# A change to a kernel

A Trainium2 kernel in raw Bass. Each change is traced through the code before it is run; then its result is given, and at the end why.

## The inputs

From the reference program:

~~~python
D_MODEL = 1024
BATCH = 1
SEQ = 512
DEPTH = 2
DEC_BATCH = 8
DEC_SEQ = 4
PAST_LEN = 4096
PAGE_SIZE = 128
MIX_WIDTH = D_MODEL
HG_HEADS = 4
HG_DK = MIX_WIDTH // 2 // HG_HEADS
HG_DV = HG_DK
RT_HEADS = 4
RT_DK = MIX_WIDTH // 2 // RT_HEADS
RT_DV = RT_DK
HG_W = HG_HEADS * HG_DK
RT_W = RT_HEADS * RT_DK
PROJ_COLS = 4 * HG_W + 4 * RT_W
SPLITS = [HG_W, 2 * HG_W, 3 * HG_W, 4 * HG_W, 4 * HG_W + RT_W, 4 * HG_W + 2 * RT_W, 4 * HG_W + 3 * RT_W]
N_META = 16
CHUNK = 64
CONV_W = 3
D_FF = 2816
ROPE_BASE = 10000.0
LN_EPS = 1e-5
F_EPS = 1e-6
ALPHA = (2 * DEPTH) ** 0.25
BETA = (8 * DEPTH) ** -0.25
kernel_name = 'hymba_hgrn2_retention_convffn_step'
_drawn_inputs = setup_inputs
def setup_inputs(seed: int = 0) -> dict:
    key = jax.random.key(seed)
    ks = jax.random.split(key, 24)
    f32 = jnp.float32
    def nrm(k, shape, s):
        return jax.random.normal(k, shape, f32) * s
    col_scale = jnp.concatenate([jnp.ones((2 * HG_W,), f32), jnp.full((HG_W,), BETA, f32), jnp.ones((HG_W,), f32),
                                 jnp.ones((2 * RT_W,), f32), jnp.full((RT_W,), BETA, f32), jnp.ones((RT_W,), f32)])
    return {
        'x_prompt': nrm(ks[0], (BATCH, SEQ, D_MODEL), 1.0),
        'x_sample': nrm(ks[1], (DEC_BATCH, DEC_SEQ, D_MODEL), 1.0),
        'state_hgrn': nrm(ks[2], (DEPTH, DEC_BATCH, HG_HEADS, HG_DK, HG_DV), 0.5),
        'state_ret': nrm(ks[3], (DEPTH, DEC_BATCH, RT_HEADS, RT_DK, RT_DV), 1.0),
        'state_conv': nrm(ks[4], (DEPTH, DEC_BATCH, CONV_W - 1, D_FF), 1.0),
        'meta_tokens': nrm(ks[5], (N_META, D_MODEL), 1.0),
        'emb_ln_g': 1.0 + nrm(ks[6], (D_MODEL,), 0.02),
        'emb_ln_b': nrm(ks[7], (D_MODEL,), 0.02),
        'lb_logits': nrm(ks[8], (DEPTH, HG_W), 0.5),
        'w_in': nrm(ks[9], (DEPTH, D_MODEL, PROJ_COLS), D_MODEL ** -0.5) * col_scale,
        'hg_norm_g': 1.0 + nrm(ks[10], (DEPTH, HG_W), 0.02),
        'rt_gn_g': 1.0 + nrm(ks[11], (DEPTH, RT_W), 0.02),
        'rt_gn_b': nrm(ks[12], (DEPTH, RT_W), 0.02),
        'w_o': nrm(ks[13], (DEPTH, MIX_WIDTH, D_MODEL), MIX_WIDTH ** -0.5 * BETA),
        'ln1_g': 1.0 + nrm(ks[14], (DEPTH, D_MODEL), 0.02),
        'ln1_b': nrm(ks[15], (DEPTH, D_MODEL), 0.02),
        'w_a': nrm(ks[16], (DEPTH, D_MODEL, D_FF), D_MODEL ** -0.5),
        'w_b': nrm(ks[17], (DEPTH, D_MODEL, D_FF), D_MODEL ** -0.5),
        'conv_w': nrm(ks[18], (DEPTH, CONV_W, D_FF), CONV_W ** -0.5),
        'conv_b': nrm(ks[19], (DEPTH, D_FF), 0.02),
        'w_down': nrm(ks[20], (DEPTH, D_FF, D_MODEL), D_FF ** -0.5 * BETA),
        'ln2_g': 1.0 + nrm(ks[21], (DEPTH, D_MODEL), 0.02),
        'ln2_b': nrm(ks[22], (DEPTH, D_MODEL), 0.02),
    }
def setup_inputs(seed=0):
    import zlib
    import numpy as np
    out = dict(_drawn_inputs(seed))
    spreads = {}
    factors = {'hg_norm_g': 8.0, 'rt_gn_g': 8.0, 'rt_gn_b': 8.0, 'conv_b': 8.0}
    for name, (base, spread) in spreads.items():
        noise = np.random.default_rng([zlib.crc32(name.encode()), seed]).standard_normal(out[name].shape)
        drawn = base * np.exp(spread * noise) if base else spread * noise
        out[name] = __import__('jax').numpy.asarray(drawn.astype(out[name].dtype))
    for name, factor in factors.items():
        out[name] = (out[name] * factor).astype(out[name].dtype)
    return out
~~~

## The kernel

This version passes the check below. Parts that the changes do not touch are left out, as marked.

~~~python
from contextlib import ExitStack
import concourse.bass as bass
import numpy as np
from concourse import mybir
F32 = mybir.dt.float32
F16 = mybir.dt.float16
ALU = mybir.AluOpType
ACT = mybir.ActivationFunctionType
P = 128
D_MODEL = 1024
DEPTH = 2
SEQ = 512
# ... lines 13 to 16 left out
HEADS = 4
# ... lines 18 to 22 left out
TP = N_META + SEQ
TS = DEC_BATCH * DEC_SEQ
T = TP + TS
HALF = T // 2
# ... lines 27 to 33 left out
C = 48
NC = TP // C
# ... lines 36 to 40 left out
CLAMP = -44.0
# ... lines 42 to 124 left out
def hybrid_decoder_step(nc, x_prompt, x_sample, state_hgrn, state_ret, state_conv, meta_tokens, emb_ln_g, emb_ln_b,
# ... lines 126 to 145 left out
    with ExitStack() as ctx:
        def sb(name, shape, dt=F32):
            return ctx.enter_context(nc.sbuf_tensor(name, shape, dt))
        def sem(name):
            return ctx.enter_context(nc.semaphore(name))
        tab = sb("tab", [P, n_const])
        X = sb("X", [P, KT, T])
# ... lines 153 to 160 left out
        KV = sb("KV", [P, NC, NA, C])
        Fb, T1, T2, T3, B, Q, QS, QD, KE, E, V, G = (
            sb(n, [P, T + 2]) for n in ("Fb", "T1", "T2", "T3", "B", "Q", "QS", "QD", "KE", "E", "V", "G"))
# ... lines 164 to 167 left out
        KTOK, VTOK, SC = part(NC * P), part(NC * P), part(NC * P)
        S0, SN = part(DEC_BATCH * P), part(DEC_BATCH * P)
        PTR = part(RT_OFF[-1] + TAIL)
        SQ, R, TO = part(T), part(T), part(T)
# ... lines 172 to 176 left out
        S1, S2, SQT, MU, MSQ, VAR, RSTD, MR = B, Q, E, T1, T2, T3, QS, QD
        AX, CX = (T1, T2), (T3, Fb)
# ... lines 179 to 201 left out
        OT = ctx.enter_context(nc.psum_tensor("OT", [P, 2, 512], F32))
        SCR = ctx.enter_context(nc.psum_tensor("SCR", [P, 2, 512], F32))
        consts_in, params_in, x_in = sem("consts_in"), sem("params_in"), sem("x_in")
        stage_full = [sem(f"stage_full{s}") for s in range(2)]
        w_hi = [sem(f"w_hi{s}") for s in range(2)]
        w_lo = [sem(f"w_lo{s}") for s in range(2)]
        half_used = sem("half_used")
        acc_full = sem("acc_full")
        acc_read = [sem(f"acc_read{s}") for s in range(2)]
        scr_full = sem("scr_full")
        scr_read = [sem(f"scr_read{s}") for s in range(2)]
        ot_full, ot_read = sem("ot_full"), sem("ot_read")
        params_ready, lb_max, lb_exp = sem("params_ready"), sem("lb_max"), sem("lb_exp")
        kv_zero = sem("kv_zero")
        y_ready, sq_ready, sq_used, sums_ready = sem("y_ready"), sem("sq_ready"), sem("sq_used"), sem("sums_ready")
        mu_ready, var_ready, rstd_ready, mr_ready = sem("mu_ready"), sem("var_ready"), sem("rstd_ready"), sem("mr_ready")
# ... lines 218 to 225 stand in the diff
        o_copied, oc_ready, hsq_ready, hr_ready = sem("o_copied"), sem("oc_ready"), sem("hsq_ready"), sem("hr_ready")
        to_ready, oh_ready, ol_ready = sem("to_ready"), sem("oh_ready"), sem("ol_ready")
        cin_in, cst_ready, a_ready, conv_ready, gelu_ready = (
            sem("cin_in"), sem("cst_ready"), sem("a_ready"), sem("conv_ready"), sem("gelu_ready"))
        ht_ready, hh_ready, h_ready, cso_ready, cso_stored = (
            sem("ht_ready"), sem("hh_ready"), sem("h_ready"), sem("cso_ready"), sem("cso_stored"))
        out_ready, out_stored = sem("out_ready"), sem("out_stored")
# ... lines 233 to 236 left out
        def scr_hg(l, p):
            return Scratch(base(l), SCR_LN, tuple(p * n for n in SCR_HG))
# ... lines 239 to 251 left out
        def _(sp):
# ... lines 253 to 259 left out
            def load(s, j, halves_):
                sp.wait_ge(w_lo[s], 1 + j)
                for dst, src in halves_:
                    sp.dma_start(dst, src).then_inc(stage_full[s], 16)
# ... lines 264 to 294 left out
        def _(pool):
# ... lines 296 to 298 left out
            def move(ready, out, src, done):
                pool.wait_ge(params_ready, 1)
                pool.wait_ge(*ready)
                pool.dma_start(out, src).then_inc(done, 16)
# ... lines 303 to 313 left out
            with pool.Fori(0, DEPTH) as l:
                norm_middle(2 * l)
                move((acc_full, 1 + l * TILES), CIN, cin_v[ds(l * 2 * DEC_BATCH, 2 * DEC_BATCH), :], cin_in)
                with pool.Fori(0, HEADS) as p:
                    head_states(l, p, 0, s0_hg_v, sn_hg_v, fin_hg_v, SC[:, (NC - 1) * P:NC * P])
# ... lines 319 to 328 left out
        def _(pe):
# ... lines 330 to 358 left out
            def products(acc, s, width, col, wk, xh, xl, xk, n, first, final, wait_k=None, between=()):
                for k in range(n):
                    for step in between[k] if between else ():
                        step()
                    if wait_k is not None:
                        pe.wait_ge(wait_k[0], wait_k[1] + k)
                    for w, x in ((WH, xh), (WH, xl), (WL, xh)):
                        lhs = w[:, s, wk(k) * width + col:wk(k) * width + col + P]
                        begin = first and k == 0 and w is WH and x is xh
                        end = final and k == n - 1 and w is WL
                        for h in range(2):
                            last = mm(ACC[:, acc, h, 0:HALF], lhs, x[:, xk + k, h * HALF:(h + 1) * HALF], start=begin, stop=end)
                return last
            def gemm_tile(l, j, s, c, half_tile, xh, xl, wait_k=None, between=()):
                if c == 0:
                    pe.wait_ge(w_lo[s], 1 + j + 1)
                pe.wait_ge(acc_read[c], 1 + l * ACC_TILES + half_tile)
                products(c, s, 2 * P, c * P, lambda k: k, xh, xl, 0, KT, True, True, wait_k, between).then_inc(acc_full, 1)
            def job(scr, bank):
                _, free = scr.job(bank)
                pe.wait_ge(scr_read[bank], free)
            def hg_steps(l, p, scr):
                hh = l * 2 * HEADS + p
                def transposes(bank, src, c0):
                    if src is KE and c0 == 0:
                        pe.wait_ge(ew_ready, hh + 1)
                        pe.wait_ge(v_ready, hh + 1)
                    job(scr, bank)
                    for c in range(c0, min(c0 + 4, NC)):
                        n = P if c == c0 else C
                        last = nc.tensor.transpose(SCR[0:n, bank, (c - c0) * P:(c - c0 + 1) * P], src[:, C * c:C * c + n], ident)
                    last.then_inc(scr_full, 1)
                def sample_transposes():
                    job(scr, 0)
                    for n, src in enumerate((KE, V)):
                        last = nc.tensor.transpose(SCR[0:TS, 0, n * P:(n + 1) * P], src[:, TP:T], ident)
                    last.then_inc(scr_full, 1)
                def scores(c):
                    bank, c0 = (1, 0) if c < 6 else (0, 6)
                    if c == c0:
                        job(scr, bank)
                    for i in range(NA):
                        o = (c - c0) * C + i * A
                        last = mm(SCR[0:C, bank, o:o + A], KV[:, c, i, :], QS[:, c * C + i * A:c * C + (i + 1) * A], start=True, stop=True)
                    if c == NC - 1:
                        last = mm(SCR[0:TS, 0, 5 * C:5 * C + TS], KVS[:, :], QD[:, TP:T], start=True, stop=True)
                    if c in (5, NC - 1):
                        last.then_inc(scr_full, 1)
                def state_steps(bank, c0):
                    if c0 == 0:
                        pe.wait_ge(tok_ready, hh + 1)
                    job(scr, bank)
                    for c in range(c0, min(c0 + 4, NC)):
                        last = mm(SCR[:, bank, (c - c0) * P:(c - c0 + 1) * P], KTOK[0:C, c * P:(c + 1) * P],
                                  VTOK[0:C, c * P:(c + 1) * P], start=True, stop=True)
                    last.then_inc(scr_full, 1)
                def output(c):
                    if c == 0:
                        pe.wait_ge(pts_ready, hh + 1)
                        pe.wait_ge(states_ready, l * HEADS + p + 1)
                        pe.wait_ge(s0_in, 16 * (hh + 1))
                        pe.wait_ge(ot_read, 1 + l * OT_LAYER + 1 + p)
                    o = OT[:, c // 6, (c % 6) * C:(c % 6 + 1) * C]
                    if c:
                        mm(o, SC[:, (c - 1) * P:c * P], QD[:, C * c:C * c + C], start=True, stop=False)
                    mm(o, VTOK[0:C, c * P:(c + 1) * P], PTS[:, C * c:C * c + C], start=(c == 0), stop=True)
                    if c == NC - 1:
                        sample_output(QD).then_inc(ot_full, 1)
                def mean_square(bank):
                    if bank == 0:
                        pe.wait_ge(hsq_ready, hh + 1)
                    a, b = ((0, SPLIT), (SPLIT, T))[bank]
                    job(scr, bank)
                    mm(SCR[:, bank, 0:b - a], ones_h, SQ[:, a:b], start=True, stop=True).then_inc(scr_full, 1)
                steps = []
                for n, (src, c0) in enumerate((src, c0) for src in (KE, V) for c0 in (0, 4, 8)):
                    steps.append((HG_SLOTS[0][n], lambda n=n, src=src, c0=c0: transposes(n % 2, src, c0)))
                steps.append((HG_SLOTS[0][6], sample_transposes))
                steps += [(HG_SLOTS[1][c], lambda c=c: scores(c)) for c in range(NC)]
                steps += [(HG_SLOTS[2][n], lambda n=n: state_steps(1 - n % 2, 4 * n)) for n in range(3)]
                steps += [(HG_SLOTS[3][n], lambda n=n: sample_steps(hh, scr, n, n)) for n in range(2)]
                steps += [(HG_SLOTS[4][c], lambda c=c: output(c)) for c in range(NC)]
                steps += [(HG_SLOTS[5][n], lambda n=n: mean_square(n)) for n in range(2)]
                return steps
            def sample_steps(hh, scr, n, bank):
                if n == 0:
                    pe.wait_ge(vx_ready, hh + 1)
                job(scr, bank)
                mm(SCR[:, bank, :], KVTS[:, 0, :], VX[:, 4 * n:4 * n + 4, :].rearrange("p b v -> p (b v)"),
                   start=True, stop=True).then_inc(scr_full, 1)
            def sample_output(qs):
                cols_ = OT[:, 1, TP - SPLIT:REST]
                mm(cols_, KVTS[:, 1, :], PTSS[:, :], start=True, stop=False, skip_group_check=True)
# ... lines 452 to 456 left out
            def rt_steps(l, p, scr):
                hh = l * 2 * HEADS + HEADS + p
                def transposes(bank, src):
                    if src is KE:
                        pe.wait_ge(ew_ready, hh + 1)
                        pe.wait_ge(v_ready, hh + 1)
                    job(scr, bank)
                    for i in range(4):
                        last = nc.tensor.transpose(SCR[:, bank, i * P:(i + 1) * P], src[:, i * P:(i + 1) * P], ident)
                    last.then_inc(scr_full, 1)
                def rest_transposes():
                    job(scr, 0)
                    for n, src in enumerate((KE, V)):
                        nc.tensor.transpose(SCR[0:TAIL, 0, n * P:(n + 1) * P], src[:, 4 * P:TP], ident)
                        last = nc.tensor.transpose(SCR[0:TS, 0, (2 + n) * P:(3 + n) * P], src[:, TP:T], ident)
                    last.then_inc(scr_full, 1)
                def scores(n):
                    bank = 1 - n % 2
                    job(scr, bank)
                    for i, t0, t1, o in RT_JOBS[n]:
                        rows_ = P if i < 4 else TAIL
                        last = mm(SCR[0:rows_, bank, o:o + t1 - t0], KE[:, i * P:i * P + rows_], QD[:, t0:t1], start=True, stop=True)
                    if n == len(RT_JOBS) - 1:
                        last = mm(SCR[0:TS, bank, TAIL:TAIL + TS], KE[:, TP:T], QD[:, TP:T], start=True, stop=True)
                    last.then_inc(scr_full, 1)
# ... lines 482 to 488 left out
                def output(h):
                    if h == 0:
                        pe.wait_ge(pts_ready, hh + 1)
                        pe.wait_ge(s0_in, 16 * (hh + 1))
                        pe.wait_ge(ot_read, 1 + l * OT_LAYER + 1 + HEADS + 2 * p)
                    a, b = ((0, SPLIT), (SPLIT, TP))[h]
                    tiles = [i for i in range(TT5) if i * P < b]
                    for i in tiles:
                        r, t0 = (P if i < 4 else TAIL), max(a, i * P)
                        mm(OT[:, h, t0 - a:b - a], VTOK[0:r, i * P:(i + 1) * P],
                           PTR[0:r, RT_OFF[i] + t0 - i * P:RT_OFF[i] + b - i * P], start=(i == 0), stop=(i == tiles[-1]),
                           skip_group_check=True)
                    if h == 1:
                        sample_output(QS).then_inc(ot_full, 1)
# ... lines 503 to 513 left out
                steps = [(RT_SLOTS[0][0], lambda: transposes(0, KE)), (RT_SLOTS[0][1], lambda: transposes(1, V)),
                         (RT_SLOTS[0][2], rest_transposes)]
                steps += [(RT_SLOTS[1][n], lambda n=n: scores(n)) for n in range(len(RT_JOBS))]
                steps += [(RT_SLOTS[2][0], final_state)]
                steps += [(RT_SLOTS[3][n], lambda n=n: sample_steps(hh, scr, n, 1 - n)) for n in range(2)]
                steps += [(RT_SLOTS[4][h], lambda h=h: output(h)) for h in range(2)]
                steps += [(RT_SLOTS[5][n], lambda n=n: centre(1 - n)) for n in range(2)]
                steps += [(RT_SLOTS[6][0], variance)]
                return steps
            def group(l, g, steps=()):
                j = l * SLOT_UNITS + g
                for n in range(4):
                    between = [[f for slot, f in steps if slot == KT * n + k] for k in range(KT)]
                    gemm_tile(l, j, n // 2, n % 2, 2 * g + n // 2, XH, XL,
                              (x_ready, 2 * l * KT + 1) if n == 0 else None, between)
            transpose_params()
            transpose_x(Scratch((1, 1, 0)))
            with pe.Fori(0, DEPTH) as l:
                norm_stats(2 * l, l * OT_LAYER, Scratch(base(l)))
                group(l, 0)
                with pe.Fori(0, HEADS - 1) as p:
                    group(l, p + 1, hg_steps(l, p, scr_hg(l, p)))
                group(l, HEADS, hg_steps(l, HEADS - 1, scr_hg(l, HEADS - 1)))
                with pe.Fori(0, HEADS - 1) as p:
                    group(l, p + HEADS + 1, rt_steps(l, p, scr_rt(l, p)))
                for _, step in rt_steps(l, HEADS - 1, scr_rt(l, HEADS - 1)):
                    step()
                pe.wait_ge(cin_in, 16 * (l + 1))
                _, free = scr_cin(l).job(0)
                pe.wait_ge(scr_read[0], free)
                for f in range(FT):
                    last = mm(SCR[:, 0, f * 16:(f + 1) * 16], CIN[:, f * P:(f + 1) * P], ident[0:16, 0:16], start=True, stop=True)
                last.then_inc(scr_full, 1)
                with pe.Fori(0, 2) as i:
# ... lines 548 to 585 left out
        def _(act):
# ... lines 587 to 589 left out
            for l in range(DEPTH):
                loads.append((rows[0:CONV_W * FT, l, :], conv_w[l].rearrange("j (f p) -> (j f) p", p=P)))
                loads.append((rows[CONV_W * FT:ROWS01, l, :], conv_b[l].rearrange("(f p) -> f p", p=P)))
            norms = [(emb_ln_g, emb_ln_b)] + [pr for l in range(DEPTH) for pr in ((ln1_g[l], ln1_b[l]), (ln2_g[l], ln2_b[l]))]
            for n, pr in enumerate(norms):
                for h, src in enumerate(pr):
                    loads.append((rows[16 * n + 8 * h:16 * n + 8 * h + 8, 2, :], src.rearrange("(k p) -> k p", p=P)))
            for at_, src in ((ROW_HG, hg_norm_g), (ROW_RG, rt_gn_g), (ROW_RB, rt_gn_b), (ROW_LB, lb_logits)):
                loads.append((rows[at_:at_ + 8, 2, :], src.rearrange("l (h p) -> (l h) p", p=P)))
            assert len(loads) == N_PARAM_DMAS
            for dst, src in loads:
                act.dma_start(dst, src).then_inc(params_in, 16)
# ... lines 602 to 605 left out
            def squares(n, m, y):
                act.wait_ge(y_ready, y)
                act.wait_ge(sq_used, 1 + n * KT + m)
                src = X[:, m, :] if isinstance(m, int) else X[:, ds(m, 1), :].rearrange("p o t -> p (o t)")
                f(SQT[:, 0:T], src, ACT.Square).then_inc(sq_ready, 1)
            def norm_apply(n, ot, last=False):
                act.wait_ge(ot_full, ot + 1)
                src = OT[:, :, 0:HALF]
                f(halves(MU[:, 0:T]), src, ACT.Copy)
                f(halves(MSQ[:, 0:T]), src, ACT.Square).then_inc(ot_read, 1)
# ... lines 616 to 626 left out
            def sigmoid(buf, width, done):
                f(buf[:, 0:width], buf[:, 0:width], ACT.Exp, scale=-1.0)
                act.drain()
                f(buf[:, 0:width], buf[:, 0:width], ACT.Ln, bias=1.0)
                act.drain()
                f(buf[:, 0:width], buf[:, 0:width], ACT.Exp, scale=-1.0).then_inc(done, 1)
            def read_acc(buf, c, tile, done):
                act.wait_ge(acc_full, 1 + tile + 1)
                f(halves(buf[:, 0:T]), ACC[:, c, :, 0:HALF], ACT.Copy, scale=INV_W).then_inc(acc_read[c], 1)
                if done is not None:
                    act.drain().then_inc(done, 1)
            def hg_gate(l, p):
                n = l * HEADS + p
                act.wait_ge(f_ready, n + 1)
                f(T1[:, 0:T], Fb[:, 0:T], ACT.Exp, scale=-1.0)
                act.drain()
                f(T2[:, 0:T], T1[:, 0:T], ACT.Ln, bias=1.0)
                f(T3[:, 0:T], T1[:, 0:T], ACT.Ln, bias=1.0, scale=LBT[:, ds(n, 1)]).then_inc(lnf_parts, 1)
                act.wait_ge(f2_ready, n + 1)
                f(Fb[:, 0:T], Fb[:, 0:T], ACT.Exp, scale=-1.0).then_inc(k_raw, 1)
            def hg_query(l, p, tile):
                n = l * HEADS + p
                read_acc(Q, 1, tile, None)
                act.wait_ge(q_clamped, n + 1)
                sigmoid(T1, T, q_sig)
                act.wait_ge(diff_ready, n + 1)
                f(T2[:, 0:TP], T2[:, 0:TP], ACT.Exp)
                f(T3[:, 0:T], T3[:, 0:T], ACT.Exp)
                f(EN[:, :], B[:, TP:T], ACT.Exp, scale=-1.0)
                f(E[:, 0:T], B[:, 0:T], ACT.Exp)
                for i in range(NA):
# ... lines 658 to 667 stand in the diff
                        n = min(c0 + 4, NC) - c0
                        bank = scr_bank[0]
                        full, _ = scr.job(bank)
                        act.wait_ge(scr_full, full)
                        f(dst[0:C, c0 * P:(c0 + n) * P], SCR[0:C, bank, 0:n * P], ACT.Copy).then_inc(scr_read[bank], 1)
                        scr_bank[0] = 1 - bank
                full, _ = scr.job(0)
# ... lines 675 to 678 left out
            def hg_c(l, p):
                act.wait_ge(ot_full, l * OT_LAYER + 2 + p)
                f(SQ[:, 0:SPLIT], OT[:, 0, 0:SPLIT], ACT.Square)
                f(SQ[:, SPLIT:T], OT[:, 1, 0:REST], ACT.Square).then_inc(hsq_ready, 1)
            def high_output(row, hh):
                act.wait_ge(to_ready, hh + 1)
                f(OH[:, ds(row, 1), :].rearrange("p o t -> p (o t)"), TO[:, :], ACT.Copy).then_inc(oh_ready, 1)
# ... lines 686 to 691 stand in the diff
                    f(R[:, a:b], SCR[:, bank, 0:b - a], ACT.Ln, bias=eps_h).then_inc(scr_read[bank], 1)
                act.drain()
                f(R[:, :], R[:, :], ACT.Exp, scale=-0.5).then_inc(hr_ready, 1)
                high_output(p, hh)
            def hg_stages(l, p):
                s = scr_hg(l, p)
                scr_bank[0] = 0
# ... lines 699 to 728 left out
                act.drain().then_inc(fin_ready, 1)
                act.wait_ge(ot_full, l * OT_LAYER + 2 + HEADS + 2 * p)
                f(SQ[:, 0:SPLIT], OT[:, 0, 0:SPLIT], ACT.Copy)
                f(SQ[:, SPLIT:T], OT[:, 1, 0:REST], ACT.Copy).then_inc(ot_read, 1)
                act.drain().then_inc(o_copied, 1)
            def rt_c(l, p):
                act.wait_ge(oc_ready, l * HEADS + p + 1)
# ... lines 736 to 741 stand in the diff
                act.drain()
                f(R[:, :], R[:, :], ACT.Exp, scale=-0.5).then_inc(hr_ready, 1)
                high_output(HEADS + p, hh)
            def rt_stages(l, p):
                s = scr_rt(l, p)
                return (lambda: rt_a(l, p, s)), (lambda: rt_b(l, p, s)), (lambda: rt_c(l, p)), (lambda: rt_d(l, p))
            def group(l, g, head, kind, stages=(None,) * 4):
                a, b, c, d = stages
                j, tile = l * SLOT_UNITS + g, l * TILES + 4 * g
                hh = l * 2 * HEADS + kind * HEADS + head
                split_hi(1, j, (acc_full, 1 + tile))
                if a is not None:
                    a()
                if kind == 0:
                    hg_gate(l, head)
                if b is not None:
                    b()
# ... lines 759 to 770 stand in the diff
            last.then_inc(scr_read[0], 1)
            act.drain().then_inc(params_ready, 1)
            nc.scalar.preload_act_table_set("natural_log_exp_and_others")
            act.wait_ge(lb_max, 1)
            f(LE[:, 1:3, :], LE[:, 1:3, :], ACT.Exp).then_inc(lb_exp, 1)
            with act.Fori(0, KT) as m:
                squares(0, m, 1)
            with act.Fori(0, DEPTH) as l:
                nc.scalar.preload_act_table_set("natural_log_exp_and_others")
                split_hi(0, l * SLOT_UNITS, (acc_full, 1 + l * TILES))
                norm_apply(2 * l, l * OT_LAYER)
                act.wait_ge(cso_stored, 16 + 32 * l)
                group(l, 0, 0, 0)
                with act.Fori(0, HEADS - 1) as p:
                    group(l, p + 1, p + 1, 0, hg_stages(l, p))
# ... lines 786 to 791 stand in the diff
                act.wait_ge(scr_full, full)
                f(CST[:, :, :], SCR[:, 0, 0:FT * 16].rearrange("p (f b) -> p f b", f=FT), ACT.Copy).then_inc(scr_read[0], 1)
                act.drain().then_inc(cst_ready, 1)
                with act.Fori(0, 2) as i:
                    for n in range(4):
                        if n % 2 == 0:
                            split_hi(1 - n // 2, l * SLOT_UNITS + 8 + i + n // 2, (acc_full, 1 + l * TILES + O_TILE + 4 * i + n))
                        squares(2 * l + 1, 4 * i + n, 2 + 2 * l * KT + 4 * i + n)
# ... lines 800 to 860 left out
        def _(dve):
            tt, ts, stt = nc.vector.tensor_tensor, nc.vector.tensor_scalar, nc.vector.scalar_tensor_tensor
            def split_lo(s, j, width=UNIT):
                dve.wait_ge(w_hi[s], j + 1)
                stt(out=WL[:, s, 0:width], in0=stage[:, s, 0:width], scalar=W_SCALE, in1=WH[:, s, 0:width],
                    op0=ALU.mult, op1=ALU.subtract).then_inc(w_lo[s], 1)
# ... lines 867 to 877 left out
            def residual(l, n, m, c, tile):
                dve.wait_ge(acc_full, 1 + l * TILES + tile + 1)
                stt(out=halves(row(m)), in0=ACC[:, c, :, 0:HALF], scalar=INV_W / ALPHA, in1=halves(row(m)),
                    op0=ALU.mult, op1=ALU.add).then_inc(acc_read[c], 1)
                dve.drain().then_inc(y_ready, 1)
                add_sums(n, m)
            def norm_apply(n, scr, last=False):
# ... lines 885 to 892 left out
                ts(VAR[:, 0:T], VAR[:, 0:T], 0.0, None, ALU.max).then_inc(var_ready, 1)
                dve.wait_ge(rstd_ready, n + 1)
                tt(MR[:, 0:T], MU[:, 0:T], RSTD[:, 0:T], ALU.mult).then_inc(mr_ready, 1)
                for m in range(KT + 2):
                    if m < KT:
                        tt(X[:, m, :], X[:, m, :], RSTD[:, 0:T], ALU.mult).then_inc(ln_mul, 1)
# ... lines 899 to 901 left out
            def hg_gate(l, p, tile):
                n = l * HEADS + p
                dve.wait_ge(acc_full, 1 + tile + 1)
                ts(halves(Fb[:, 0:T]), ACC[:, 0, :, 0:HALF], INV_W, CLAMP, ALU.mult, ALU.max).then_inc(acc_read[0], 1)
# ... lines 906 to 910 left out
                ts(T3[:, 0:T], T3[:, 0:T], LOG_F_MIN, None, ALU.max)
                dve.drain()
                nc.vector.tensor_tensor_scan(B[:, 0:T], keep, T3[:, 0:T], 0.0, ALU.mult, ALU.add)
                dve.wait_ge(k_raw, n + 1)
                ts(Fb[:, 0:T], Fb[:, 0:T], OMLB[:, ds(n, 1)], None, ALU.mult)
                dve.drain()
            def hg_query(l, p, j, tile, mixed):
                n, hh = l * HEADS + p, l * 2 * HEADS + p
                Bc = B[:, 0:TP].rearrange("p (c t) -> p c t", c=NC)
                Kc = Fb[:, 0:TP].rearrange("p (c t) -> p c t", c=NC)
                dve.wait_ge(acc_full, 1 + tile + 1)
                dve.wait_ge(acc_read[1], 1 + l * ACC_TILES + 2 * p + 1)
                ts(T1[:, 0:T], Q[:, 0:T], CLAMP, None, ALU.max).then_inc(q_clamped, 1)
# ... lines 924 to 926 left out
                tt(T3[:, 0:TP].rearrange("p (c t) -> p c t", c=NC), bcast(B[:, C - 1:TP:C], C), Bc, ALU.subtract)
# ... lines 928 to 934 left out
                tt(Q[:, 0:T], Q[:, 0:T], T1[:, 0:T], ALU.mult)
                dve.drain()
                dve.wait_ge(exps_ready, n + 1)
                tt(KE[:, 0:T], Fb[:, 0:T], T3[:, 0:T], ALU.mult)
                tt(KVS[:, :], Fb[:, TP:T], EN[:, :], ALU.mult)
                for i in range(NA):
                    w = A * (i + 1)
                    tt(KV[:, :, i, 0:w], KV[:, :, i, 0:w], Kc[:, :, 0:w], ALU.mult)
                tt(QS[:, 0:TP], Q[:, 0:TP], T2[:, 0:TP], ALU.mult)
                split_lo(0, j)
                if mixed is not None:
                    dve.wait_ge(ot_full, mixed)
                tt(QD[:, 0:T], Q[:, 0:T], E[:, 0:T], ALU.mult)
                dve.drain().then_inc(ew_ready, 1)
            def rotate(c, dst):
                tt(halves(T1[0:64, 0:T]), ACC[64:P, c, :, 0:HALF], halves(sinT[64:P, :]), ALU.mult)
                tt(halves(T1[64:P, 0:T]), ACC[0:64, c, :, 0:HALF], halves(sinT[0:64, :]), ALU.mult)
                tt(halves(T2[:, 0:T]), ACC[:, c, :, 0:HALF], halves(cosT), ALU.mult).then_inc(acc_read[c], 1)
                dve.drain()
                tt(dst[:, 0:T], T1[:, 0:T], T2[:, 0:T], ALU.add)
            def rt_key(tile):
                dve.wait_ge(acc_full, 1 + tile + 1)
                rotate(0, KE)
            def rt_query(l, p, j, tile, mixed):
                dve.wait_ge(acc_full, 1 + tile + 1)
                split_lo(0, j)
                if mixed is not None:
                    dve.wait_ge(ot_full, mixed)
                rotate(1, QD)
# ... lines 964 to 974 stand in the diff
                tt(VX[:, :, :], KVTS[:, 1:2, :].to_broadcast([TS, DEC_BATCH, P]), bcast(seqm[0:TS, :], P),
                   ALU.mult).then_inc(vx_ready, 1)
            def sample_states(hh, scr, banks, decayed):
                dve.wait_ge(s0_in, 16 * (hh + 1))
                dve.wait_ge(sn_stored, 16 + 16 * hh)
                decayed()
                dve.drain()
# ... lines 982 to 987 left out
            def hg_b(l, p, scr):
                hh = l * 2 * HEADS + p
                expand_values(hh)
                for bank, c0, n in ((1, 0, 6), (0, 6, 5)):
                    full, _ = scr.job(bank)
                    dve.wait_ge(scr_full, full)
                    last = tt(PTS[:, c0 * C:(c0 + n) * C].rearrange("p (c t) -> p c t", c=n),
                              SCR[0:C, bank, 0:n * C].rearrange("p (c t) -> p c t", c=n),
                              mask48[0:C, :].unsqueeze(1).to_broadcast([C, n, C]), ALU.mult)
                    if bank == 0:
                        last = tt(PTSS[:, :], SCR[0:TS, 0, 5 * C:5 * C + TS], mask32[0:TS, :], ALU.mult)
# ... lines 999 to 1002 left out
                for c0 in (0, 4, 8):
                    full, _ = scr.job(bank)
                    if c0:
                        dve.drain()
                    dve.wait_ge(scr_full, full)
                    for c in range(c0, min(c0 + 4, NC)):
                        u, s = SCR[:, bank, (c - c0) * P:(c - c0 + 1) * P], SC[:, c * P:(c + 1) * P]
                        if c == 0:
                            last = nc.vector.tensor_copy(s, u)
                        else:
                            if c > c0:
                                dve.drain()
                            last = stt(out=s, in0=SC[:, (c - 1) * P:c * P], scalar=E[:, C * c + C - 1:C * c + C], in1=u,
                                       op0=ALU.mult, op1=ALU.add)
# ... lines 1017 to 1021 left out
                sample_states(hh, scr, (0, 1), lambda: tt(SNb, S0b, bcast(last_e, P), ALU.mult))
# ... lines 1023 to 1026 left out
            def hg_d(l, p):
                hh = l * 2 * HEADS + p
                dve.wait_ge(hr_ready, hh + 1)
                tt(TO[:, 0:SPLIT], OT[:, 0, 0:SPLIT], R[:, 0:SPLIT], ALU.mult)
                tt(TO[:, SPLIT:T], OT[:, 1, 0:REST], R[:, SPLIT:T], ALU.mult).then_inc(ot_read, 1)
                dve.drain()
                stt(out=TO[:, :], in0=TO[:, :], scalar=par[:, ds(l * HEADS + 2 * P + ROW_HG + p, 1)], in1=G[:, 0:T],
                    op0=ALU.mult, op1=ALU.mult).then_inc(to_ready, 1)
                low_output(p, hh)
            def hg_stages(l, p):
                s = scr_hg(l, p)
# ... lines 1038 to 1040 left out
            def rt_a(l, p, scr):
                hh = l * 2 * HEADS + HEADS + p
                bank = 1
                for job in RT_JOBS:
                    full, _ = scr.job(bank)
                    dve.wait_ge(scr_full, full)
                    for i, t0, t1, o in job:
                        r = P if i < 4 else TAIL
                        u, w = t0 - i * P, t1 - t0
                        last = tt(PTR[0:r, RT_OFF[i] + u:RT_OFF[i] + u + w], SCR[0:r, bank, o:o + w],
                                  tab[0:r, ds(decay_at + p * TP + u, w)], ALU.mult)
                    if job is RT_JOBS[-1]:
                        last = tt(PTSS[:, :], SCR[0:TS, bank, TAIL:TAIL + TS], tab[0:TS, ds(cols["mask_rt"][0] + p * TS, TS)], ALU.mult)
# ... lines 1054 to 1057 left out
            def rt_b(l, p, scr):
                hh = l * 2 * HEADS + HEADS + p
                scr.job(0)
                sample_states(hh, scr, (1, 0), lambda: ts(SN[:, :], S0[:, :], tab[:, ds(cols["gamma4"][0] + p, 1)], None, ALU.mult))
# ... lines 1062 to 1067 left out
            def rt_d(l, p):
                hh = l * 2 * HEADS + HEADS + p
                dve.wait_ge(hr_ready, hh + 1)
                tt(TO[:, :], TO[:, :], R[:, :], ALU.mult)
                dve.drain()
                ts(TO[:, :], TO[:, :], par[:, ds(l * HEADS + 2 * P + ROW_RG + p, 1)],
                   par[:, ds(l * HEADS + 2 * P + ROW_RB + p, 1)], ALU.mult, ALU.add)
                dve.drain()
                tt(TO[:, :], TO[:, :], G[:, 0:T], ALU.mult).then_inc(to_ready, 1)
# ... lines 1077 to 1082 left out
            def group(l, g, head, kind, stages=(None,) * 4, mixed=None):
                a, b, c, d = stages
                j, tile = l * SLOT_UNITS + g, l * TILES + 4 * g
                hh = l * 2 * HEADS + kind * HEADS + head
                split_lo(1, j)
                if a is not None:
                    a()
                if kind == 0:
                    hg_gate(l, head, tile)
                else:
                    rt_key(tile)
                if b is not None:
                    b()
                if kind == 0:
# ... lines 1097 to 1107 stand in the diff
            lb = par[:, 2 * P + ROW_LB:2 * P + ROW_LB + 2 * HEADS].rearrange("p (l h) -> p l h", l=DEPTH)
            for l in range(DEPTH):
                ts(CW2[:, l * FT:(l + 1) * FT], par[:, l * P + 2 * FT:l * P + 3 * FT], INV_W, None, ALU.mult)
            tt(LE[:, 0, :], lb[:, 0, :], lb[:, 1, :], ALU.max)
            dve.drain()
            for l in range(DEPTH):
                last = tt(LE[:, 1 + l, :], lb[:, l, :], LE[:, 0, :], ALU.subtract)
            last.then_inc(lb_max, 1)
# ... lines 1116 to 1120 left out
            for l in range(DEPTH):
                tt(LE[:, 1 + l, :], LE[:, 1 + l, :], LE[:, 3, :], ALU.mult)
# ... lines 1123 to 1128 left out
            ts(OMLB[:, :], LBT[:, :], -1.0, 1.0, ALU.mult, ALU.add)
# ... lines 1130 to 1143 left out
            with dve.Fori(0, DEPTH) as l:
                ot0 = l * OT_LAYER
                split_lo(0, l * SLOT_UNITS)
                norm_apply(2 * l, Scratch(base(l)))
                group(l, 0, 0, 0)
                with dve.Fori(0, HEADS - 1) as p:
                    group(l, p + 1, p + 1, 0, hg_stages(l, p), ot0 + 2 + p)
# ... lines 1151 to 1156 stand in the diff
                with dve.Fori(0, 2) as i:
                    for n in range(4):
                        if n % 2 == 0:
                            split_lo(1 - n // 2, l * SLOT_UNITS + 8 + i + n // 2)
                        residual(l, 2 * l + 1, 4 * i + n, n % 2, O_TILE + 4 * i + n)
                norm_apply(2 * l + 1, scr_ln1(l))
                dve.wait_ge(cst_ready, l + 1)
# ... lines 1164 to 1168 left out
                with dve.Fori(0, FT // 2) as i:
                    n0 = l * FT + 2 * i
                    split_lo(1, l * SLOT_UNITS + 10 + i)
                    for c in range(2):
# ... lines 1173 to 1177 left out
                        stt(out=cx[:, 0:TP], in0=ax[:, 1:1 + TP], scalar=w1, in1=cx[:, 0:TP], op0=ALU.mult, op1=ALU.add)
                        dve.drain()
                        cs = cx[:, TP:T].rearrange("p (b t) -> p b t", t=DEC_SEQ)
                        stt(out=cs, in0=AS[:, :, 1:5], scalar=w1, in1=cs, op0=ALU.mult, op1=ALU.add)
                        stt(out=cx[:, 0:TP], in0=ax[:, 0:TP], scalar=w0, in1=cx[:, 0:TP], op0=ALU.mult, op1=ALU.add)
# ... lines 1183 to 1185 left out
                        stt(out=cs, in0=AS[:, :, 0:4], scalar=w0, in1=cs, op0=ALU.mult, op1=ALU.add)
                        dve.drain().then_inc(conv_ready, 1)
                    split_lo(0, l * SLOT_UNITS + 11 + i)
                    for c in range(2):
# ... lines 1190 to 1192 left out
                        stt(out=halves(cx[:, 0:T]), in0=ACC[:, c, :, 0:HALF], scalar=INV_W, in1=halves(cx[:, 0:T]),
                            op0=ALU.mult, op1=ALU.mult).then_inc(acc_read[c], 1)
# ... lines 1195 to 1203 left out
                        if not (last and c == 1):
                            split_lo(0, l * SLOT_UNITS + 22 + 2 * q + c, UNIT_D)
                        residual(l, 2 * l + 2, 2 * q + c, c, D_TILE + 2 * q + c)
                with dve.Fori(0, KT // 2 - 1) as q:
                    down(q, False)
                down(KT // 2 - 1, True)
            norm_apply(2 * DEPTH, Scratch(base(DEPTH)), last=True)
# ... lines 1211 to 1219 stand in the diff
_OUTS = [(1, SEQ, D_MODEL), (DEC_BATCH, DEC_SEQ, D_MODEL), (DEPTH, 1, HEADS, P, P), (DEPTH, DEC_BATCH, HEADS, P, P),
         (DEPTH, 1, HEADS, P, P), (DEPTH, DEC_BATCH, HEADS, P, P), (DEPTH, 1, CONV_W - 1, D_FF),
         (DEPTH, DEC_BATCH, CONV_W - 1, D_FF)]
def kernel(**inputs):
    import concourse.bacc as _bacc
    from concourse.bass_utils import run_bass_kernel_spmd as _run
    nc = _bacc.Bacc("TRN2", target_bir_lowering=False, num_devices=1)
    arrays, args = {}, []
    for name in _INS:
        a = np.ascontiguousarray(inputs[name])
        arrays[f"in_{name}_dram"] = a
        args.append(nc.dram_tensor(f"in_{name}_dram", a.shape, mybir.dt.from_np(a.dtype), kind="ExternalInput").ap())
    tables = const_tables()
    arrays["in_tables_dram"] = tables
    args.append(nc.dram_tensor("in_tables_dram", tables.shape, F32, kind="ExternalInput").ap())
    for i, shape in enumerate(_OUTS):
        args.append(nc.dram_tensor(f"out_{i}_dram", shape, F32, kind="ExternalOutput").ap())
# ... lines 1237 to 1239 left out
~~~

## The check

Each version is built for the chip and then run in the instruction-level simulator with its race detector on. The run must end, and the outputs must be finite and agree with the reference within bounds. A version can fail by a data race, a semaphore race, a deadlock, NaN or inf, wrong values, a read of memory that it has not written, or a refusal by the build. The simulator fills memory that was never written with NaN and refuses most reads of bytes that still belong to an earlier tile. The race detector takes semaphore waits and drains, with what follows from them, as order. Queue order serves between TensorE's matmuls and transposes, except in the row-tile case below; on another engine it does not order a compute instruction's write after an earlier compute instruction's read, whatever the distance. It also counts as data races, when nothing orders them, two engines on one PSUM bank and 32-partition quadrant, reads included; two matmuls from different row tiles of one tiling mode into one bank and quadrant; and two Pool instructions in which different Q7 cores both read or both write the same 16 partitions, the cores being counted from each operand's start partition. A wait on an engine's compute instruction covers its earlier compute instructions. Most reads of SBUF or PSUM bytes last written under another tensor's name are refused, padding included.

## Change 1, to the kernel above

~~~diff
--- before.py
+++ after.py
@@ -218,8 +218,8 @@
         ln_mul, ln_sub, ln_out, x_ready = sem("ln_mul"), sem("ln_sub"), sem("ln_out"), sem("x_ready")
         f_ready, lnf_parts, f2_ready, k_raw = sem("f_ready"), sem("lnf_parts"), sem("f2_ready"), sem("k_raw")
         q_clamped, q_sig, diff_ready, exps_ready = sem("q_clamped"), sem("q_sig"), sem("diff_ready"), sem("exps_ready")
-        ew_ready, v_ready, g_raw, g_clamped, g_sig = (
-            sem("ew_ready"), sem("v_ready"), sem("g_raw"), sem("g_clamped"), sem("g_sig"))
+        ew_ready, v_ready, g_raw, g_clamped, g_sig, g_ready = (
+            sem(n) for n in ("ew_ready", "v_ready", "g_raw", "g_clamped", "g_sig", "g_ready"))
         tok_ready, vx_ready, pts_ready, states_ready = sem("tok_ready"), sem("vx_ready"), sem("pts_ready"), sem("states_ready")
         sn_ready, s0_in, sn_stored, fin_stored, fin_ready = (
             sem("sn_ready"), sem("s0_in"), sem("sn_stored"), sem("fin_stored"), sem("fin_ready"))
@@ -658,10 +658,9 @@
                     w = KV[:, :, i, 0:A * (i + 1)]
                     last = f(w, w, ACT.Exp)
                 last.then_inc(exps_ready, 1)
-            def out_gate(hh, tile):
-                read_acc(G, 1, tile, g_raw)
+            def out_gate(hh):
                 act.wait_ge(g_clamped, hh + 1)
-                sigmoid(T1, T, g_sig)
+                sigmoid(R, T, g_sig)
             def hg_a(l, p, scr):
                 for dst in (KTOK, VTOK):
                     for c0 in (0, 4, 8):
@@ -686,6 +685,7 @@
             eps_h = tab[:, eps_at + 5:eps_at + 6]
             def hg_d(l, p, scr):
                 hh = l * 2 * HEADS + p
+                act.wait_ge(g_ready, hh + 1)
                 for bank, (a, b) in enumerate(((0, SPLIT), (SPLIT, T))):
                     full, _ = scr.job(bank)
                     act.wait_ge(scr_full, full)
@@ -736,6 +736,7 @@
                 f(SQ[:, :], TO[:, :], ACT.Square).then_inc(hsq_ready, 1)
             def rt_d(l, p):
                 hh = l * 2 * HEADS + HEADS + p
+                act.wait_ge(g_ready, hh + 1)
                 act.wait_ge(ot_full, l * OT_LAYER + 3 + HEADS + 2 * p)
                 f(R[:, 0:SPLIT], OT[:, 0, 0:SPLIT], ACT.Ln, bias=eps_h)
                 f(R[:, SPLIT:T], OT[:, 1, 0:REST], ACT.Ln, bias=eps_h).then_inc(ot_read, 1)
@@ -759,12 +760,14 @@
                 if kind == 0:
                     hg_query(l, head, tile + 1)
                 split_hi(0, j + 1, (acc_full, 1 + tile + 2))
+                if stages[3] is not None:
+                    out_gate(hh - 1)
                 if c is not None:
                     c()
                 read_acc(V, 0, tile + 2, v_ready)
                 if d is not None:
                     d()
-                out_gate(hh, tile + 3)
+                read_acc(G, 1, tile + 3, g_raw)
             act.wait_ge(scr_full, 1)
             for b, n in ((0, ROWS01), (1, ROWS01), (2, ROWS2)):
                 last = f(par[:, b * P:b * P + n], SCR[:, 0, b * P:b * P + n], ACT.Copy)
@@ -786,6 +789,7 @@
                 group(l, HEADS, 0, 1, hg_stages(l, HEADS - 1))
                 with act.Fori(0, HEADS - 1) as p:
                     group(l, p + HEADS + 1, p + 1, 1, rt_stages(l, p))
+                out_gate((l + 1) * 2 * HEADS - 1)
                 for stage_ in rt_stages(l, HEADS - 1):
                     stage_()
                 full, _ = scr_cin(l).job(0)
@@ -964,11 +968,12 @@
                 dve.drain()
                 tt(QS[:, TP:T], QD[:, TP:T], tab[:, ds(cols["q_dec"][0] + p * TS, TS)], ALU.mult)
                 dve.drain().then_inc(ew_ready, 1)
+            def clamp_gate(hh):
+                dve.wait_ge(g_raw, hh + 1)
+                ts(R[:, :], G[:, 0:T], CLAMP, None, ALU.max).then_inc(g_clamped, 1)
             def out_gate(hh):
-                dve.wait_ge(g_raw, hh + 1)
-                ts(T1[:, 0:T], G[:, 0:T], CLAMP, None, ALU.max).then_inc(g_clamped, 1)
                 dve.wait_ge(g_sig, hh + 1)
-                tt(G[:, 0:T], G[:, 0:T], T1[:, 0:T], ALU.mult)
+                tt(G[:, 0:T], G[:, 0:T], R[:, :], ALU.mult).then_inc(g_ready, 1)
                 dve.drain()
             def expand_values(hh):
                 dve.wait_ge(tok_ready, hh + 1)
@@ -1097,11 +1102,13 @@
                     hg_query(l, head, j + 1, tile + 1, mixed)
                 else:
                     rt_query(l, head, j + 1, tile + 1, mixed)
+                if d is not None:
+                    out_gate(hh - 1)
                 if c is not None:
                     c()
                 if d is not None:
                     d()
-                out_gate(hh)
+                clamp_gate(hh)
             for counter in (*w_lo, acc_full, *acc_read, ot_read, sq_used, h_ready):
                 dve.drain().then_inc(counter, 1)
             dve.wait_ge(params_ready, 1)
@@ -1151,6 +1158,7 @@
                 group(l, HEADS, 0, 1, hg_stages(l, HEADS - 1), ot0 + 1 + HEADS)
                 with dve.Fori(0, HEADS - 1) as p:
                     group(l, p + HEADS + 1, p + 1, 1, rt_stages(l, p), ot0 + 2 + HEADS + 2 * p)
+                out_gate((l + 1) * 2 * HEADS - 1)
                 for stage_ in rt_stages(l, HEADS - 1):
                     stage_()
                 zero_sums()
@@ -1211,9 +1219,9 @@
 N_PARAM_DMAS = 2 * DEPTH + 2 * (2 * DEPTH + 1) + 4
 RT_JOBS = [[(0, 0, SPLIT, 0)], [(0, SPLIT, TP, 0)], [(1, P, TP, 0)],
            [(2, 2 * P, TP, 0), (3, 3 * P, TP, TP - 2 * P)], [(4, 4 * P, TP, 0)]]
-HG_SLOTS = ([1, 1, 2, 3, 4, 5, 6], [6, 7, 7, 8, 8, 9, 9, 10, 10, 11, 11], [11, 12, 13], [14, 15],
-            [18, 18, 19, 19, 20, 20, 21, 21, 22, 22, 23], [27, 28])
-RT_SLOTS = ([1, 2, 3], [4, 5, 6, 7, 8], [9], [10, 11], [13, 14], [18, 19], [26])
+HG_SLOTS = ([3, 3, 4, 4, 5, 5, 6], list(range(6, 17)), [17, 18, 19], [20, 21],
+            [24, 24, 25, 25, 26, 26, 27, 27, 28, 28, 29], [31, 31])
+RT_SLOTS = ([3, 4, 5], [6, 7, 8, 9, 10], [11], [12, 13], [15, 16], [21, 22], [28])
 _INS = ['x_prompt', 'x_sample', 'state_hgrn', 'state_ret', 'state_conv', 'meta_tokens', 'emb_ln_g', 'emb_ln_b',
         'lb_logits', 'w_in', 'hg_norm_g', 'rt_gn_g', 'rt_gn_b', 'w_o', 'ln1_g', 'ln1_b', 'w_a', 'w_b', 'conv_w',
         'conv_b', 'w_down', 'ln2_g', 'ln2_b']
~~~

### Trace

1. The diff, hunk by hunk.
 - Semaphores: `g_ready` is added.
 - ACT `out_gate(hh)`: loses `read_acc(G, ...)`, and its sigmoid works in `R` instead of `T1`.
 - ACT `hg_d` and `rt_d`: gain `act.wait_ge(g_ready, hh + 1)`.
 - ACT `group`: calls `out_gate(hh - 1)` after `split_hi(0, j + 1, ...)`, and ends with `read_acc(G, 1, tile + 3, g_raw)`.
 - ACT tail: calls `out_gate((l + 1) * 2 * HEADS - 1)` before the last `rt_stages`.
 - DVE: the clamp becomes `clamp_gate` (G to R, `g_clamped`). `out_gate` multiplies G by R and increments `g_ready`. `group` calls `out_gate(hh - 1)` before `c` and `clamp_gate(hh)` last, and the tail gets the same call as ACT.
 - `HG_SLOTS` and `RT_SLOTS`: the PE steps move to later slots of the four gemm tiles.

2. Gate indices. In layer 0, group 1, `hh` is 1, so both engines call `out_gate(0)`. `hg_d` for p=0 waits `g_ready >= 1`. At group 4, `hh = 4`, so the call is `out_gate(3)`, and the stage is `hg_stages(l, 3)`, which waits for 4. The tail of layer 0 calls `out_gate(7)`, and `rt_d` for p=3 has hh=7 and waits for 8. Group 0 of layer 1 has no stages and skips the call. The counts match.

3. Can R be overwritten while it is still read? `clamp_gate` writes R after DVE's `hg_d`, whose reads of R are followed by `dve.drain()`. `rt_d` has a drain after its read too. ACT's sigmoid waits on `g_clamped`. DVE's `out_gate` waits on `g_sig`. ACT's next write, `f(R[:, a:b], ...)`, waits on `g_ready`, which sits on the multiply that reads R. Each handover has its semaphore. R is `part(T)`; the definition of `part` is left out, but R has full width T, and `clamp_gate` writes all of it before the sigmoid reads it.

4. Can G be overwritten early? ACT's `read_acc(G, ...)` ends the group. The previous head's G is last read by `stt(... in1=G[:, 0:T] ...).then_inc(to_ready, 1)`, and `high_output` in `hg_d` waits `to_ready` before that. `g_raw` rides on a drain after the copy, so `clamp_gate` reads finished data. Closed.

5. T1 no longer passes through the gate. After heads 0 to 2, ACT's next write to it, in `hg_gate`, waits `f_ready`, which DVE's later `hg_gate` supplies, after the `Q` by `T1` multiply and its drain. The removed group-end `g_sig` wait is replaced on DVE by `g_raw`, whose drain covers the earlier ACT work of that group.

6. Now the slots. `group` on PE puts slot `KT * n + k` into tile n, with KT = 8: tile 0 is slots 0 to 7, tile 1 is 8 to 15, tile 2 is 16 to 23, tile 3 is 24 to 31. `gemm_tile` runs `pe.wait_ge(acc_read[c], 1 + l * ACC_TILES + half_tile)` before `products`, so a step in slot 24 or later is issued only after tile 3's wait. For tile 3, c = 1 and `half_tile = 2 * g + 1`.
 The hg outputs stood at 18 to 23, all in tile 2. Now they stand at 24 to 29, all in tile 3. `output(NC - 1)`, which increments `ot_full`, moves from slot 23 to 29.

7. First trips, group 1 (kind 0, mixed = ot0 + 2). Tile 3 waits for the read of tile 1, the query. ACT supplies it in `read_acc(Q, 1, tile, None)` inside `hg_query`, with no wait on `ot_full` before it. DVE's `hg_query` stops at `dve.wait_ge(ot_full, mixed)` before QD; PE reaches slot 29 regardless, once `pts_ready` and `states_ready` come from `hg_b`, whose scores (6 to 16), state products (17 to 19) and sample products (20, 21) are all issued before tile 3. `mean_square` in slot 31 waits `hsq_ready`, which ACT's `hg_c` gives after `ot_full`; its `out_gate(hh - 1)` needs DVE's `g_clamped` from the preceding group. Does this close? DVE passes `mixed` after slot 29, and ACT passes `ot_full` likewise. Groups 1 to 3 proceed. The exact stage tuples are left out, but neither assignment makes ACT's query read wait on an output.

8. Group 4 (`group(l, HEADS, 0, 1, hg_stages(l, HEADS - 1), ot0 + 1 + HEADS)`) is different: it is kind 1 with hg steps on PE. Who increments `acc_read[1]` for its query tile? ACT calls `hg_query` only for kind 0. DVE's `rt_query` does, in this order: `dve.wait_ge(acc_full, 1 + tile + 1)`, `split_lo(0, j)`, `dve.wait_ge(ot_full, mixed)`, `rotate(1, QD)`. The increment `.then_inc(acc_read[c], 1)` is on the third instruction of `rotate`.
 Numbers for layer 0: ot0 = 0, mixed = 5. `hg_c` waits `l * OT_LAYER + 2 + p`, so head p = 3 makes `ot_full` 5. Its increment is in `output(10)`, slot 29.
 PE in tile 3 of g = 4 waits `acc_read[1] >= 1 + 9 = 10`. The start value is 1; groups 0 to 3 give 2 each, making 9. The tenth must be this group's query read. The G tile that ACT reads is tile 3 itself, so it cannot supply it.

9. Thus PE stands before tile 3 waiting for DVE's `rotate`. DVE stands before `rotate` waiting for `ot_full >= 5`, whose instruction lies inside tile 3. Can another `ot_full` increment fill it? The norm gives 1, heads 0 to 2 give 2 to 4, and the rt outputs come only from group 5. None can. With slot 23 the old table issued the output in tile 2, ahead of this wait; that margin is gone.

10. The rt groups place their outputs at 15 and 16, before tile 3, so `mixed` there has no such circle. The final rt head uses no slots.

11. Forecast: the R and G handovers hold, and no race shows before group 4 of layer 0. There PE and DVE are expected to wait on each other on every schedule, so the run should stop in a deadlock.

Verdict before the run: it deadlocks (chance of passing: 3 in 100).

### Result

The version deadlocked.

~~~text
DeadlockException: Deadlock detected!
simulate(): machine quiescent with 10 timeline(s) still parked — deadlock:
  Core 0: PE waits for ACT, ACT waits for PE.
  The program has branches, so an instruction said to be still to come may never run.
  Core 0: PE is stuck at I-1667 (EventSemaphore, just after kernel.py:370): acc_read1 (Sem112) is 9 and must be >= 10. ACT I-3472 (Activation, kernel.py:635) adds 1 on each pass of its loop, and ACT is stuck in that loop at I-3727; 13 more instructions would add to it.
  Core 0: ACT is stuck at I-3727 (Activation, kernel.py:680): ot_full (Sem116) is 4 and must be >= 5. PE I-614 (Matmult, kernel.py:353) adds 1 on each pass of its loop, and PE is stuck in that loop at I-1667; 8 more instructions would add to it.
  Core 0: PL is stuck at I-5950 (FusedRegOps, just before kernel.py:302): ot_full (Sem116) is 4 and must be >= 5. PE I-614 (Matmult, kernel.py:353) adds 1 on each pass of its loop, and PE is stuck in that loop at I-1667; 8 more instructions would add to it.
  Core 0: SP is stuck at I-5926 (FusedRegOps, just before kernel.py:263): w_lo1 (Sem108) is 6 and must be >= 7. DVE I
~~~

## Trying a fix

Steps 8 and 9 found it: `acc_read1` is 9 and needs 10, while `ot_full` is 4 and needs 5. ACT stands in `hg_c`; DVE's line is cut off. The eleven outputs must be issued before tile 3, thus at slot 23 or earlier.

~~~diff
--- before.py
+++ after.py
@@ -1221,5 +1221,5 @@
            [(2, 2 * P, TP, 0), (3, 3 * P, TP, TP - 2 * P)], [(4, 4 * P, TP, 0)]]
 HG_SLOTS = ([3, 3, 4, 4, 5, 5, 6], list(range(6, 17)), [17, 18, 19], [20, 21],
-            [24, 24, 25, 25, 26, 26, 27, 27, 28, 28, 29], [31, 31])
+            [22, 22, 22, 22, 22, 23, 23, 23, 23, 23, 23], [31, 31])
 RT_SLOTS = ([3, 4, 5], [6, 7, 8, 9, 10], [11], [12, 13], [15, 16], [21, 22], [28])
 _INS = ['x_prompt', 'x_sample', 'state_hgrn', 'state_ret', 'state_conv', 'meta_tokens', 'emb_ln_g', 'emb_ln_b',
~~~

`output(10)` in slot 23 raises `ot_full` to 5 before PE waits for tile 3, so `rotate` can supply the tenth `acc_read[1]`. The list keeps eleven entries and the order of the PE steps, so the scratch counts stand. The rt outputs at 15 and 16 need only `rt_key`'s read. The main risk is a race or wait in groups 4 to 8 or the tail, which the deadlock hid, around R, G or left-out stages. Chance of passing: 80 in 100.

The patched version passed the check.

The run confirms that the cycle is gone and the R and G handovers pass; it was not run on a chip. The patch cures the fault but gives up the outputs' place in tile 3 in all groups. "must be issued before tile 3" holds only for group `HEADS`; by the code its own slot table would do. That DVE raises `pts_ready` and `states_ready` before `rt_query` in that group rests on the left-out stage tuple of `hg_stages`; the passing run bears it out. The message names ACT's read at line 635 as an adder to `acc_read1`, but by the code the tenth increment is DVE's, in `rotate`. "need only `rt_key`'s read": `output` also waits on `pts_ready`, `s0_in` and `ot_read`. "groups 4 to 8": `group` ends at 7.

## Why change 1 failed

If the accumulator read on which a tile waits itself waits for a matmul step's increment, that step must be issued before the tile's wait. The rule comes from PE's program order and from `rt_query`, which passes `mixed` before `rotate(1, QD)`. The older table protected these lines by ending the outputs in the third tile.

The waits are semaphore waits in the program, so by the code a chip would hang too (not run).

The trace in hindsight. Steps 8 and 9 decided it and hold. Step 4 names the last read of G for the hg heads only; for the rt heads it is the multiply of `TO` by `G` in DVE's `rt_d`, which also raises `to_ready`, and the `high_output` in ACT's `rt_d` waits for it. Step 5 leans on left-out lines for where `f_ready` is raised, and step 7 on left-out stage tuples. The first run settles that groups 1 to 3 of layer 0 got past their fourth tiles with the new table. The patched version leaves the R and G handovers of steps 3 and 4 unchanged, which settles them for the checker.

To carry over. When steps interleaved with matmul tiles are moved to later slots, compare each moved increment with the accumulator wait of every tile whose wait it now follows, separately for every group where another engine's read of the accumulator waits on that increment.
